# A change to a kernel

A Trainium2 kernel in raw Bass. Each change is traced through the code before it is run; then its result is given, and at the end why.

## The inputs

From the reference program:

~~~python
D_MODEL = 1024
BATCH = 1
SEQ = 2048
DEPTH = 1
CONV_WIDTH = D_MODEL // 2
CONV_KERNEL = 31
SSM_WIDTH = D_MODEL // 2
SSM_GROUP = 16
SSM_GROUPS = SSM_WIDTH // SSM_GROUP
SSM_STATE = 64
FFN_HIDDEN = ((8 * D_MODEL + 3 * 256 - 1) // (3 * 256)) * 256
IN_COLS = 2 * CONV_WIDTH + SSM_WIDTH + 2 * D_MODEL
N_MOD = 6
EPS = 1e-6
DT_MIN = 1e-3
DT_MAX = 1e-1
kernel_name = "hybrid_conv_s5_gated_block"
_drawn_inputs = setup_inputs
def setup_inputs(seed: int = 0) -> dict:
    key = jax.random.key(seed)
    ks = jax.random.split(key, 32)
    f32 = jnp.float32
    L, D, G, P, H = DEPTH, D_MODEL, SSM_GROUPS, SSM_STATE, SSM_GROUP
    def nrm(k, shape, fan_in):
        return jax.random.normal(k, shape, f32) * fan_in ** -0.5
    def gain(k, shape):
        return 1.0 + 0.05 * jax.random.normal(k, shape, f32)
    n_idx = jnp.arange(P, dtype=f32)
    a_re = -0.5 + 0.01 * jax.random.normal(ks[8], (L, G, P), f32)
    a_im = math.pi * n_idx[None, None, :] + 0.01 * jax.random.normal(ks[9], (L, G, P), f32)
    log_dt = jax.random.uniform(ks[10], (L, G), f32, math.log(DT_MIN), math.log(DT_MAX))
    return {
        "x": jax.random.normal(ks[0], (BATCH, SEQ, D), f32),
        "c": jax.random.normal(ks[1], (BATCH, D), f32),
        "w_ada": nrm(ks[2], (L, D, N_MOD * D), D) * 0.5,
        "b_ada": 0.02 * jax.random.normal(ks[3], (L, N_MOD * D), f32),
        "norm1_g": gain(ks[4], (L, D)),
        "w_in": nrm(ks[5], (L, D, IN_COLS), D),
        "conv_w": nrm(ks[6], (L, CONV_KERNEL, CONV_WIDTH), CONV_KERNEL),
        "conv_b": 0.02 * jax.random.normal(ks[7], (L, CONV_WIDTH), f32),
        "conv_ln_g": gain(ks[11], (L, CONV_WIDTH)),
        "conv_ln_b": 0.02 * jax.random.normal(ks[12], (L, CONV_WIDTH), f32),
        "conv_proj": nrm(ks[13], (L, CONV_WIDTH, D), CONV_WIDTH),
        "ssm_a_re": a_re,
        "ssm_a_im": a_im,
        "ssm_b_re": nrm(ks[14], (L, G, P, H), 2 * H),
        "ssm_b_im": nrm(ks[15], (L, G, P, H), 2 * H),
        "ssm_c_re": nrm(ks[16], (L, G, H, P), P),
        "ssm_c_im": nrm(ks[17], (L, G, H, P), P),
        "ssm_d": jax.random.normal(ks[18], (L, SSM_WIDTH), f32),
        "ssm_log_dt": log_dt,
        "ssm_glu": nrm(ks[19], (L, SSM_WIDTH, 2 * D), SSM_WIDTH),
        "w_out": nrm(ks[20], (L, D, D), D),
        "norm2_g": gain(ks[21], (L, D)),
        "w_ffn_in": nrm(ks[22], (L, D, 2 * FFN_HIDDEN), D),
        "w_ffn_out": nrm(ks[23], (L, FFN_HIDDEN, D), FFN_HIDDEN),
        "final_g": gain(ks[24], (D,)),
    }
def setup_inputs(seed=0):
    import zlib
    import numpy as np
    out = dict(_drawn_inputs(seed))
    spreads = {}
    factors = {'b_ada': 3.234,
     'norm1_g': 8.0,
     'conv_b': 8.0,
     'conv_ln_g': 8.0,
     'conv_ln_b': 25.82,
     'ssm_a_re': 64.0,
     'ssm_a_im': 64.0,
     'ssm_b_re': 64.0,
     'ssm_b_im': 64.0,
     'ssm_c_re': 64.0,
     'ssm_c_im': 64.0,
     'ssm_log_dt': 64.0,
     'norm2_g': 3.82}
    for name, (base, spread) in spreads.items():
        noise = np.random.default_rng([zlib.crc32(name.encode()), seed]).standard_normal(out[name].shape)
        drawn = base * np.exp(spread * noise) if base else spread * noise
        out[name] = __import__('jax').numpy.asarray(drawn.astype(out[name].dtype))
    for name, factor in factors.items():
        out[name] = (out[name] * factor).astype(out[name].dtype)
    return out
~~~

## The kernel

This version passes the check below. Parts that the changes do not touch are left out, as marked.

~~~python
from contextlib import ExitStack
import numpy as np
import concourse.bass as bass
from concourse import mybir
ALU = mybir.AluOpType
ACT = mybir.ActivationFunctionType
F32 = mybir.dt.float32
F32R = mybir.dt.float32r
BF16 = mybir.dt.bfloat16
I32 = mybir.dt.int32
P = 128
EPS = 1e-6
class Steps:
    def __init__(self, sem, stages):
        self.sem, self.at, self.names, self.next = sem, {}, dict(stages), {}
        total = 0
        for stage, names in stages:
# ... lines 18 to 22 left out
    def step(self, stage, name):
        want = self.names[stage][self.next[stage]]
        assert want == name, f"{stage}: {name} where {want} stands"
        self.next[stage] += 1
        return self.sem, 1
    def after(self, stage, name):
        return self.sem, self.at[stage, name]
    def finished(self):
        for stage, n in self.next.items():
            assert n == len(self.names[stage]), (stage, self.names[stage][n])
def build(nc, x, c, w_ada, b_ada, norm1_g, w_in, conv_w, conv_b, conv_ln_g, conv_ln_b, conv_proj,
          ssm_a_re, ssm_a_im, ssm_b_re, ssm_b_im, ssm_c_re, ssm_c_im, ssm_d, ssm_log_dt, ssm_glu,
          w_out, norm2_g, w_ffn_in, w_ffn_out, final_g, out):
    SEQ, D = x.shape[1], x.shape[2]
    TAPS, CW = conv_w.shape[1], conv_w.shape[2]
    G, NST, HG = ssm_b_re.shape[1:]
    FF = w_ffn_out.shape[1]
    SW = G * HG
    TB = 512
    NB = SEQ // TB
    TT = TB // P
    KD = D // P
    KC = CW // P
    KS = SW // P
    KF = FF // P
    T = P // HG
    NC = TB // T
# ... lines 50 to 54 left out
    HALF = D // 2
    ADA = 8
    SLABS = [(k, h, r) for h in range(2) for r in range(2) for k in range(2)]
# ... lines 58 to 90 left out
    NG = SEQ // (2 * TB)
    NPAIR = KF
# ... lines 93 to 95 left out
    KH = KD // 2
# ... lines 97 to 118 left out
    x_d, out_d = x[0], out[0]
# ... lines 120 to 126 left out
    with ExitStack() as ctx:
# ... lines 128 to 142 left out
        h_hi = place("h_hi", [P, KD, TB], F32R)
        h_lo = place("h_lo", [P, KD, TB], F32R)
# ... lines 145 to 150 left out
        ident = place("ident", [P, P])
# ... lines 152 to 154 left out
        zero1, eps1, half_pi, sign, nsign = (place(n, [P, 1], at=unit_at + 32 * i) for i, n in enumerate(
            ("zero1", "eps1", "half_pi", "sign", "nsign")))
        part128 = place("part128", [P, 1], at=unit_at + 352)
        ss, sd, rs, ss2, sd2, rs2 = (place(n, [P, TT], at=unit_at + 160 + 32 * i) for i, n in enumerate(
            ("ss", "sd", "rs", "ss2", "sd2", "rs2")))
        mod = place("mod", [P, 4 * KD])
        vt = place("vt", [P, 6 * KD + 3 * KD + 3 * KC])
        bmod, ng = vt[:, 0:6 * KD], vt[:, 7 * KD:9 * KD]
        cvec = vt[:, 9 * KD:].rearrange("p (a k) -> p a k", a=3)
        scale = [place(f"scale{n}", [P, KD]) for n in range(2)]
# ... lines 165 to 191 left out
        xs = place("xs", [P, TT, D])
# ... lines 193 to 214 left out
        stage = [[place(f"stage{kh}{c}", [P, KH, TB], at=h_at + (2 * kh + c) * 8192) for c in R2]
                 for kh in R2]
# ... lines 217 to 243 left out
        def early(at, end, *buffers):
            cursor[0] = at
            made = [place(*b) for b in buffers]
# ... lines 247 to 256 stand in the diff
        wm, = early(ms_at, end_kept, ("wm", [P, G, T, HG]))
        sv, jexp, jer, jei, b1, ptmp, modrow, zc, dvec, ddiag, zt, one_row, turns = early(
            mc_at, ms_at, ("sv", [P, 12, G]), ("jexp", [P, T + 1, G]), ("jer", [P, T + 1, G]),
            ("jei", [P, T + 1, G]), ("b1", [P, G, HG]), ("ptmp", [P, G, HG]), ("modrow", [4, HALF]),
            ("zc", [P, KD, 7]), ("dvec", [HG, G]), ("ddiag", [HG, G, HG]), ("zt", [P, P]),
            ("one_row", [P, 7]), ("turns", [P, 2]))
        kst, = early(ms_at, end_kept, ("kst", [HG, G, T, HG]))
        ada = [place(f"ada{s}", [P, KD // 2, HALF], at=a) for s, a in enumerate(
            (ync_at, ync_at + 8192, ync_at + 16384, ms_at, ms_at + 8192, turn_at, turn_at + 8192, h_at))]
        acc = place("acc", [P, D], at=spare_at)
        cact = vt[:, 6 * KD:7 * KD]
        ada_part = g2b
        bank = [ctx.enter_context(nc.psum_tensor(f"bank{i}", [P, 512], F32)) for i in range(8)]
        Z, Q = [0, 1, 2, 3], [4, 5, 6, 7]
        def sem(name):
            return ctx.enter_context(nc.semaphore(name))
        R = range
        norm_act = ["ns0", "ns1", "ns2", "ns3", "nsd"]
# ... lines 275 to 280 stand in the diff
        gl = lambda lo, hi: [f"gl{i}" for i in R(lo, hi)]
        TURN = [[0, 1, 2], [3, 4, 5], [6, 7], []]
        MADE = ["g1", "sh2", "sc2", "g2"]
        by_row = lambda b: MADE[b][0] == "g"
        ad = lambda b: ["ad0", "ad1"] if by_row(b) else ["ad0"]
        def pe_steps(b):
            ssm_in_ = lambda *ms: [f"us{m}" for m in ms]
# ... lines 288 to 301 left out
            names += ad(b) + [f"cp{m}" for m in R(KD)]
            for f in R(2):
                for j in R(KD // 2):
# ... lines 305 to 311 stand in the diff
            if b == 0:
                names = [f"us{m}" for m in R(KS)] + ["ug0"] + [f"wt{n}" for n in R(8)] + ["kr", "kt", "ug1", "ug2"]
                names += [f"kk{n}" for n in R(8)] + ["ka", "sk", "ck", "ug3"] + [f"S{q}" for q in R(NQ)]
            else:
                names = ["ug0", "us0", "us1", "ug1", "us2", "us3", "ug2"] + [f"S{q}" for q in R(NQ)] + ["ug3"]
# ... lines 317 to 320 left out
            sq_ = [f"sq{m}" for m in R(KC)]
            names += (["zb0"] + sq_ + ["zb1"] if b else ["zb0", "zb1"] + sq_) + norm_act[:TT] + ["lsd", "nsd"]
# ... lines 323 to 329 stand in the diff
        tiles_01 = [tm for t in R(TAPS) for tm in ((t, 0), (t, 1))]
        CONV = [[tiles_01[:10], tiles_01[10:24], tiles_01[24:] + tiles_23[:-14], tiles_23[-14:]]]
# ... lines 332 to 357 left out
        vec = Steps(sem("vector_done"), [("pro", ["nms", "nr"] + h_dve)] + [(b, dve_steps(b)) for b in R(NB)])
        def is_z(n):
            return n[0] in "uzh" or n[:2] in ("gl", "cp")
        plan, uses = {}, {i: [] for i in R(8)}
# ... lines 362 to 368 left out
        for st, names in [("pro", pe_pro)] + list(enumerate(pe_mix)):
            z = 0
            for n in names:
                if n[:2] == "oc" or n[0] == "v" or n in ("bx", "sums"):
                    continue
                if st != "pro" and n[0] == "h":
# ... lines 375 to 380 stand in the diff
                if (st, n) in plan:
                    uses[plan[st, n]].append((st, n))
            assert z % 4 == 0
        conv_bank = lambda m: bank[4 + m % 2]
        def reader(stage, n):
            if n[:2] in ("us", "gl", "zb", "ug", "wt", "kk", "ad") or n[0] in "SY":
# ... lines 387 to 401 left out
        xs_in = sem("xs_in")
        uz_out, u8_in, y_out, yz_in = ([sem(f"{n}{m}") for m in R(KS)] for n in ("uz_out", "u8_in", "y_out", "yz_in"))
        xr_in = [sem(f"xr_in{s}") for s in R(4)]
        x2_out = [sem(f"x2_out{s}") for s in R(4)]
# ... lines 406 to 424 left out
        outs = Steps(sem("outs_done"), [(g, i4("W") + i4("C11 sum", "C11 gated", "C11 rows") + i4("U2", "U3")
# ... lines 426 to 456 left out
            return KH2 * (len(SUMMED) * g + SUMMED.index(name)) + k + 1
        def low_count(g, name, k):
# ... lines 459 to 465 stand in the diff
        part_in = [sem(f"part_in{half}") for half in R2]
        part_scaled = sem("part_scaled")
# ... lines 468 to 471 left out
        pro_v = sem("prologue_vector")
# ... lines 473 to 476 left out
        mark = {}
        chunk_used = []
        for b, names in enumerate(pe_mix):
            chunk_used.append([tensor.after(b, n) for n in names if n[:2] in ("us", "gl", "ua", "ug", "oc")
                               or n in ("o03", "o13") or (n[:2] in ("cp", "za", "zb") and int(n[2]) % 2)])
# ... lines 482 to 485 left out
        def _(dve):
            v = nc.vector
            def link(ins, name=None):
                mark["n"] = mark.get("n", 0) + 1
                ins.then_inc(pro_v, 1)
                dve.wait_ge(pro_v, mark["n"])
                if name:
                    mark[name] = mark["n"]
# ... lines 494 to 515 left out
            def low(lo, src, hi, stage, step):
                v.tensor_tensor(lo, src, hi.bitcast(F32), ALU.subtract).then_inc(*vec.step(stage, step))
            def norm_mean(stage):
                dve.wait_ge(*scal.after(stage, "ns3"))
                v.tensor_scalar(ss[:], ss[:], 1.0 / D, EPS, ALU.mult, ALU.add).then_inc(*vec.step(stage, "nms"))
            def norm_root(stage):
                dve.wait_ge(*scal.after(stage, "nsd"))
                v.reciprocal(rs[:], sd[:]).then_inc(*vec.step(stage, "nr"))
            def norm_scale(stage):
                wait_self(stage, "nr")
                for i in R(TT):
                    v.tensor_scalar(xs[:, i, :], xs[:, i, :], rs[:, i:i + 1], None, ALU.mult)\
                        .then_inc(*vec.step(stage, f"nx{i}"))
            def h_split(stage, k):
                dve.wait_ge(*scal.after(stage, f"h{k}"))
                low(h_lo[:, k, :], bank[plan[stage, f"h{k}"]][:], h_hi[:, k, :], stage, f"hl{k}")
            def group_split(b, k):
                dve.wait_ge(*scal.after(b, f"h{k}"))
                name, j = ("B11", "B21")[k // KH], k % KH
                low(xc_lo[name][:, j, :], stage[k // KH][0][:, j, :], xc_hi[name][:, j, :], b, f"hl{k}")
            def scale_of(which):
                link(v.tensor_scalar(scale[which][:], mod[:, (2 * which + 1) * KD:(2 * which + 2) * KD],
# ... lines 538 to 545 stand in the diff
                _, half, rows = SLABS[n]
                sums = acc[:, half * HALF:(half + 1) * HALF]
                dve.wait_ge(ada_in[n % ADA], 16 * (n // ADA + 1))
                for j in R(KD // 2):
                    k = rows * KD // 2 + j
                    if k == 0:
                        link(v.tensor_scalar(sums, ada[n % ADA][:, j, :], cact[:, k:k + 1], None, ALU.mult))
                    else:
                        link(v.scalar_tensor_tensor(out=sums, in0=ada[n % ADA][:, j, :], scalar=cact[:, k:k + 1],
# ... lines 555 to 564 stand in the diff
            qr, qi, nr, den = (sv[:, n, :] for n in R(8, 12))
            dve.wait_ge(*scal.after("pro", "dt"))
            link(v.tensor_tensor(lg, dt, ar, ALU.mult))
            link(v.tensor_tensor(jexp[:], iota_f[:, 0:T + 1].unsqueeze(2).broadcast_to([P, T + 1, G]),
                                 lg.unsqueeze(1).broadcast_to([P, T + 1, G]), ALU.mult))
# ... lines 570 to 615 stand in the diff
            link(v.tensor_copy(bank[4][:], flat2(b1)))
# ... lines 617 to 622 stand in the diff
                link(v.tensor_tensor(part, second, by_h(jei[:, j, :]), ALU.mult))
                link(v.tensor_tensor(wm[:, :, s, :], wm[:, :, s, :], part, ALU.add), "wm" if s == T - 1 else None)
            dve.wait_ge(*tensor.after("pro", "v2"))
            link(v.tensor_copy(cwt[:].rearrange("p m t -> p (m t)"), bank[7][:, 0:KC * TAPS]), "cwt")
            link(v.tensor_scalar(ph, th, float(T), None, ALU.mult))
            reduce_angle(ph, ph, t0)
# ... lines 629 to 660 left out
            dve.wait_ge(*scal.after("pro", "m8"))
            link(v.tensor_copy(mag_k[:, :, 1:], mag_t[:].unsqueeze(2).broadcast_to([P, G, NC])))
            gated(0, 2)
            def x_sum(g, name):
# ... lines 665 to 676 left out
                if name == "T3":
                    dve.wait_ge(xsum_done, xsum_count(g, "T2"))
                    if g == 0:
                        wait_self(NB - 1, f"hl{KH - 1}")
                if name == "B22":
                    dve.wait_ge(xlo_done, xcount(g, "T1"))
                if name == "T4":
                    dve.wait_ge(xlo_done, xcount(g, "B21")) if g else wait_self(NB - 1, f"hl{KD - 1}")
# ... lines 685 to 689 left out
            def mixers(b, last=False):
# ... lines 691 to 711 left out
                def turned(q):
# ... lines 713 to 784 left out
                def channel_sum(dst, src, name):
                    sums = bank[4][:]
# ... lines 787 to 905 left out
            for q in R(N1):
# ... lines 907 to 909 left out
                sums = g < NG - 1 and n == NPAIR - 2
# ... lines 911 to 983 left out
            def combine(p, i):
# ... lines 985 to 987 left out
                def step(dst, x1, x2, op, name, after=None):
                    if after:
                        dve.wait_ge(*outs.after(g, f"{after}{i}"))
                    v.tensor_tensor(dst, x1, x2, op).then_inc(*outs.step(g, f"{name}{i}"))
                def rows_of(quarter_name, half, f, src, first):
                    cols = slice(f * HALF, (f + 1) * HALF)
# ... lines 994 to 1024 left out
            def final_over(g, half):
# ... lines 1026 to 1029 left out
                v.reciprocal(rs[:], sd[:]).then_inc(final_dve, 1)
# ... lines 1031 to 1037 left out
            def end_rows(n):
# ... lines 1039 to 1046 left out
                v.reciprocal(rs[:, part], sd[:, part]).then_inc(*end_dve.step(n, "over"))
# ... lines 1048 to 1068 left out
            for n, (lo_, hi_) in enumerate(ENDS):
# ... lines 1070 to 1072 left out
        @block.scalar
        def _(act):
            s = nc.scalar
# ... lines 1076 to 1087 stand in the diff
                    if i:
                        act.wait_ge(*scal.after(stage, f"ns{i - 1}"))
                    s.activation(junk[:], xs[:, i, :], ACT.Square, accum_out=ss[:, i:i + 1])\
                        .then_inc(*scal.step(stage, f"ns{i}"))
                act.wait_ge(*vec.after(stage, "nms"))
                s.activation(sd[:], ss[:], ACT.Sqrt).then_inc(*scal.step(stage, "nsd"))
            def h_staged(dst, src, k):
                return s.activation(dst, src, ACT.Identity, scale=scale[1][:, k:k + 1],
                                    bias=mod[:, 2 * KD + k:2 * KD + k + 1])
            def group_tile(b, k):
                act.wait_ge(*tensor.after(b, f"h{k}"))
                turned, kh, j = bank[plan[b, f"h{k}"]][:], k // KH, k % KH
                h_staged(stage[kh][0][:, j, :], turned, k).then_inc(*scal.step(b, f"hh{k}"))
                h_staged(xc_hi[("B11", "B21")[kh]][:, j, :], turned, k).then_inc(*scal.step(b, f"h{k}"))
# ... lines 1102 to 1132 stand in the diff
            def state_matrix():
                for n in R(8):
                    act.wait_ge(*tensor.after(0, f"wt{n}"))
                    s.activation(wm[:, 4 * n:4 * n + 4, :, :].rearrange("p g s h -> p (g s h)"),
                                 bank[plan[0, f"wt{n}"]][:], ACT.Copy).then_inc(*scal.step(0, f"wt{n}"))
                act.wait_ge(*scal.after(0, "wt7"))
                act.dma_start(wt_d, wm[:].rearrange("p g s h -> p g (s h)")).then_inc(wt_out, 16)
            def angle_turns():
                act.wait_ge(pro_v, mark["angles"])
# ... lines 1142 to 1146 left out
            def rotation_tables():
                act.wait_ge(pro_v, mark["kargs"])
                s.activation(cos_t[:], sin_t[:], ACT.Abs).then_inc(*scal.step(0, "ka"))
                act.wait_ge(*scal.after(0, "ka"))
                s.activation(sin_t[:], sin_t[:], ACT.Sin, scale=nsign[:, 0:1]).then_inc(*scal.step(0, "sk"))
                s.activation(cos_t[:], cos_t[:], ACT.Sin, scale=-1.0, bias=half_pi[:, 0:1]).then_inc(*scal.step(0, "ck"))
            def kernel_tiles():
                act.wait_ge(pro_v, mark["vm"])
# ... lines 1155 to 1161 left out
            def store_kernel(*steps):
                act.wait_ge(pro_v, mark["kst"])
# ... lines 1164 to 1173 left out
            def x_high(g, name):
# ... lines 1175 to 1180 left out
                s.activation(flat(xc_hi[name]), staged(g, name), ACT.Copy).then_inc(xhi_done, 1)
            def mixers(b, next_x, row, which, last=False):
                def ssm_input(m):
                    act.wait_ge(*tensor.after(b, f"us{m}"))
                    s.activation(uz[:, m, :, :].rearrange("p s c -> p c s"),
                                 bank[plan[b, f"us{m}"]][:].rearrange("p (c s) -> p c s", s=T), ACT.Copy)\
                        .then_inc(*scal.step(b, f"us{m}"))
                    act.wait_ge(*scal.after(b, f"us{m}"))
# ... lines 1189 to 1228 left out
                for q in R(NQ):
                    act.wait_ge(*tensor.after(b, f"S{q}"))
                    s.activation(wst[:, q * GQ:(q + 1) * GQ, 1:], bank[plan[b, f"S{q}"]][:]
                                 .rearrange("p (g k) -> p g k", g=GQ), ACT.Copy).then_inc(*scal.step(b, f"S{q}"))
# ... lines 1233 to 1402 left out
            def stage_rows(rp, n):
                half, cols = divmod(rp, 2)
# ... lines 1405 to 1490 left out
            def copy_m1(p, i):
# ... lines 1492 to 1495 left out
                s.activation(vsum[:, i, :], bank[OUT_BANKS[p % 2][i]][:], ACT.Copy).then_inc(v_copied, 1)
# ... lines 1497 to 1500 left out
            def final_stat(g, half, i):
                blk = 2 * g + half
                act.wait_ge(*outs.after(g, f"{('C12', 'C21')[half]} rows{i}"))
# ... lines 1504 to 1510 left out
            def second_squares(i):
                act.wait_ge(*outs.after(NG - 1, f"C22 rows{i}"))
# ... lines 1513 to 1516 left out
            def final_root(g, half):
                blk = 2 * g + half
                act.wait_ge(final_dve, 6 * blk + 1)
                s.activation(sd[:], ss[:], ACT.Sqrt).then_inc(final_act, 1)
            def end_rows(n):
                lo_, hi_ = ENDS[n]
                part = slice(lo_, hi_)
                for i in R(lo_, hi_):
                    act.wait_ge(*outs.after(NG - 1, f"C21 rows{i}"))
# ... lines 1526 to 1537 left out
                s.activation(sd[:, part], ss[:, part], ACT.Sqrt).then_inc(*end_act.step(n, "root"))
# ... lines 1539 to 1553 left out
            for n in R(N2):
# ... lines 1555 to 1559 left out
                if p == 0 and k == 8:
# ... lines 1561 to 1563 left out
                    act.dma_start(fgb[:], final_g.partition_broadcast(P)).then_inc(fg_in, 16)
# ... lines 1565 to 1581 left out
            def half_row(i):
# ... lines 1583 to 1585 left out
                s.activation(x3[0][i][:], x3[0][i][:], ACT.Copy, scale=rs[:, i:i + 1]).then_inc(half_rows, 1)
# ... lines 1587 to 1596 left out
        def _(pe):
            t = nc.tensor
            pe.wait_ge(consts, 7)
# ... lines 1600 to 1607 stand in the diff
                pe.wait_ge(ada_in[n % ADA], 16 * (n // ADA + 1))
# ... lines 1609 to 1631 stand in the diff
                    pe.wait_ge(*free)
            def transposes(stage, k):
                wait_bank(stage, f"h{k}")
                if k == 0:
                    pe.wait_ge(*(scal if stage == "pro" else vec).after(stage, f"nx{TT - 1}"))
                for i in R(TT):
# ... lines 1638 to 1657 stand in the diff
                for n in R(2):
                    for j in R(4):
                        ins = t.transpose(bank[4 + n][:, j * P:(j + 1) * P], cx[:, n, j, :], ident[:])
# ... lines 1661 to 1667 left out
            def kernel_tiles():
                pe.wait_ge(pro_v, mark["vm"])
# ... lines 1670 to 1680 left out
            def mixers(b, last=False):
# ... lines 1682 to 1686 left out
                def layer(name, ws, first_col, width, kt, xh, xl):
                    wait_bank(b, name)
                    hi = w_hi[ws][:].rearrange("p (k n) -> p k n", n=width)
                    lo = w_lo[ws][:].rearrange("p (k n) -> p k n", n=width)
# ... lines 1691 to 1696 stand in the diff
                def gates(*tiles):
                    for i in tiles:
                        layer(f"gl{i}", next_chunk(), 0, P, KD, h_hi, h_lo)
# ... lines 1700 to 1784 left out
                pe.wait_ge(*vec.after(b, f"ynl{KC - 1}"))
                def second_half(*tiles):
                    pe.wait_ge(rows2_act, 2 * TT + 1)
                    for k in tiles:
                        if k < 4:
                            pe.wait_ge(*vec.after(b, f"mt{KD - 1}"))
# ... lines 1791 to 1802 left out
                for f in R(2):
                    for j in R(KD // 2):
# ... lines 1805 to 1809 left out
                        for kk, i in by_banks if j == 0 else by_rows:
# ... lines 1811 to 1814 left out
                            cols = slice(i * P, (i + 1) * P)
# ... lines 1816 to 1835 left out
            def product(q, i):
# ... lines 1837 to 1851 left out
                for j in R(KH):
                    cols = slice(j * P, (j + 1) * P)
# ... lines 1854 to 1886 left out
            def out_tile(n, i):
# ... lines 1888 to 1892 left out
                cols = slice(i * P, (i + 1) * P)
# ... lines 1894 to 1913 left out
        def _(pool):
            g = nc.gpsimd
            g.memset(ident[:], 0.0).then_inc(consts, 1)
# ... lines 1917 to 1919 left out
            g.iota(iota_i[:], pattern=[[1, NC + 1]], base=0, channel_multiplier=0).then_inc(consts, 1)
# ... lines 1921 to 1923 left out
            g.memset(eps1[:], EPS).then_inc(x2_out[0], 1)
            g.memset(half_pi[:], float(np.pi / 2)).then_inc(x2_out[1], 1)
            g.memset(mean_w[:], 1.0 / CW).then_inc(x2_out[2], 1)
            g.memset(carry[:], 0.0).then_inc(x2_out[3], 1)
# ... lines 1928 to 1930 left out
            g.memset(one_row[:], 0.0).then_inc(ones_set, 1)
# ... lines 1932 to 1935 left out
            g.memset(sign[0:NST, :], -1.0).then_inc(cleared, 1)
            pool.wait_ge(ones_set, 1)
            g.memset(one_row[:, 3:4], 1.0).then_inc(ones_set, 1)
            g.memset(nsign[0:NST, :], 1.0).then_inc(consts, 1)
            g.tensor_copy(iota_f[:], iota_i[:]).then_inc(consts, 1)
            g.memset(part128[:], 1.0 / P).then_inc(cleared, 1)
            pool.wait_ge(*scal.after("pro", "cs"))
            pool.wait_ge(cleared, 3)
            def scale_part(part, k, half):
                cols = slice(half * HALF, (half + 1) * HALF)
                factor = (cact[:, k:k + 1] if k < KD else part128[:]).broadcast_to([P, HALF])
                pool.wait_ge(part_in[half], 16 * (NA * part + k + 1))
                if k == 0 and half == 0:
                    pool.wait_ge(*(tensor.after(part - 1, ad(part - 1)[-1]) if part else tensor.after("pro", "mt")))
                g.tensor_tensor((ada_part if k else acc)[:, cols], ada_part[:, cols], factor, ALU.mult)\
                    .then_inc(part_scaled, 1)
            def add_part(part, k, half):
                cols = slice(half * HALF, (half + 1) * HALF)
# ... lines 1954 to 1956 left out
                g.tensor_tensor(acc[:, cols], acc[:, cols], ada_part[:, cols], ALU.add).then_inc(part_added[half], 1)
# ... lines 1958 to 2004 left out
            for n in R(N2):
                i = n - (NP - 1) * KH2 - 3
                if 0 <= i < TT:
                    pool.wait_ge(hid_lo_done, low_count(NG - 1, "M5", KH2 - 1))
                    pool.wait_ge(fg_in, 16)
                    pool.wait_ge(*outs.after(NG - 1, f"C22 rows{i}"))
# ... lines 2011 to 2016 left out
                g.tensor_tensor(ow_lo[n % OW][:], fraw[n % 4][:, 0:HALF], ow_hi[n % OW][:].bitcast(F32), ALU.subtract)\
                    .then_inc(ow_lo_done, 1)
# ... lines 2019 to 2024 stand in the diff
            def load_small():
                for m in R(KC):
                    sp.dma_start(nat_w[m * TAPS:(m + 1) * TAPS, :], conv_w[0][:, m * P:(m + 1) * P])\
                        .then_inc(taps_in, 16)
                for n, (re, im) in enumerate(((ssm_c_re, ssm_c_im), (ssm_c_im, ssm_c_re))):
                    flat = lambda a: a[0].rearrange("g h p -> (g h) p").rearrange("(t q) p -> q t p", q=P)
                    sp.dma_start(cx[:, n, :, 0:NST], flat(re)).then_inc(cx_in, 16)
                    sp.dma_start(cx[:, n, :, NST:], flat(im)).then_inc(cx_in, 16)
                with nc.allow_non_contiguous_dma(reason="the skip's diagonal, 512 values"):
                    sp.dma_start(dvec[:], ssm_d[0].rearrange("(g h) -> h g", h=HG)).then_inc(dvec_in, 16)
                sp.wait_ge(cleared, 3)
                sp.dma_start(vk_d[:, :, 1, :], zt[:].unsqueeze(1).broadcast_to([P, G, P])).then_inc(zeros_in, 16)
# ... lines 2037 to 2067 left out
            for b in R(NB):
                ssm_user = [f"S{q}" for q in R(NQ)] + [f"Y{q}" for q in R(NQ) for _ in R(2)]
                def load_ssm(n):
                    if n >= SSM:
                        sp.wait_ge(*tensor.after(b, ssm_user[n - SSM]))
                    elif b:
                        sp.wait_ge(*tensor.after(b - 1, f"o1{TT - 1}"))
                        for i in R(TT):
                            sp.wait_ge(x2_out[i], 1 + 16 * 2 * b)
                    else:
                        sp.wait_ge(wt_out, 16)
                        sp.wait_ge(pro_v, mark["kargs"])
# ... lines 2080 to 2117 left out
            def load_rows(rp):
                if rp == 0:
                    for i in R(TT):
                        sp.wait_ge(x2_out[i], 1 + 16 * 2 * NB)
# ... lines 2122 to 2151 left out
            def load_quarter(g, name, j):
# ... lines 2153 to 2161 left out
                rows = slice((khalf * KH2 + lo_) * P, (khalf * KH2 + hi_) * P)
                cols = slice((2 * g + half) * TB, (2 * g + half + 1) * TB)
# ... lines 2164 to 2233 left out
~~~

## The check

Each version is built for the chip and then run in the instruction-level simulator with its race detector on. The run must end, and the outputs must be finite and agree with the reference within bounds. A version can fail by a data race, a semaphore race, a deadlock, NaN or inf, wrong values, a read of memory that it has not written, or a refusal by the build. The simulator fills memory that was never written with NaN and refuses most reads of bytes that still belong to an earlier tile. The race detector takes semaphore waits and drains, with what follows from them, as order. Queue order serves between TensorE's matmuls and transposes, except in the row-tile case below; on another engine it does not order a compute instruction's write after an earlier compute instruction's read, whatever the distance. It also counts as data races, when nothing orders them, two engines on one PSUM bank and 32-partition quadrant, reads included; two matmuls from different row tiles of one tiling mode into one bank and quadrant; and two Pool instructions in which different Q7 cores both read or both write the same 16 partitions, the cores being counted from each operand's start partition. A wait on an engine's compute instruction covers its earlier compute instructions. Most reads of SBUF or PSUM bytes last written under another tensor's name are refused, padding included.

## Change 1, to the kernel above

~~~diff
--- before.py
+++ after.py
@@ -247,10 +247,10 @@
             assert cursor[0] <= end, (buffers[0][0], cursor[0], end)
             return made
         nv_rows = 6 * KD + 3 * KD + 3 * KC
-        jarg, jtmp, nat_v, nat_a, nat_w, iota_i, iota_f, cx = early(
+        jarg, jtmp, nat_v, nat_a, nat_w, iota_i, iota_f, cx, nat_c = early(
             ssm_at, yn_at, ("jarg", [P, 2, T + 1, G]), ("jtmp", [P, T + 1, G]), ("nat_v", [nv_rows, P]),
             ("nat_a", [2 * G, P]), ("nat_w", [KC * TAPS, P]), ("iota_i", [P, NC + 1], I32),
-            ("iota_f", [P, NC + 1]), ("cx", [P, 2, 4, P]))
+            ("iota_f", [P, NC + 1]), ("cx", [P, 2, 4, P]), ("nat_c", [KD, P]))
         nat_b = early(tr_at, tr_at + 16384, ("nat_b0", [G, 2, NST, HG]), ("nat_b1", [G, 2, NST, HG]))
         vm, = early(ync_at, mc_at, ("vm", [P, G, T + 1, HG]))
         ktmp, = early(wst_at, spare_at, ("ktmp", [P, G, NC + 1]))
@@ -275,6 +275,7 @@
         norm_dve = ["nms", "nr", "nx0", "nx1", "nx2", "nx3"]
         h_steps = [f"h{k}" for k in R(KD)]
         h_act = [n for k in R(KD) for n in (f"hh{k}", f"h{k}")]
+        first_act = [n for k in R(KD) for n in ((f"hh{k}",) if k % 2 else (f"hh{k}", f"h{k}"))]
         h_dve = [f"hl{k}" for k in R(KD)]
         GY, GE = [9] + [8] * (NB - 1), [13] * NB
         pair = lambda p: (2 * p, 2 * p + 1)
@@ -305,7 +306,7 @@
                     names += [f"oc{f}{j}"] if j < KD // 2 - 1 else [f"o{f}{i}" for i in R(TT)]
                     names += [f"h{k}" for k in TURN[j]] if f == 0 else []
             return names
-        pe_pro = ["v1", "ada1", "v0", "ada3", "ada5", "ada6", "ada7", "sums", "mt"] + h_steps[0:4] + ["bx"] + h_steps[4:] + ["v2"]
+        pe_pro = ["vc", "v1", "v0", "ada1", "ada3", "bx", "ada5"] + h_steps[0:3] + ["sums", "ada7", "mt"] + h_steps[3:] + ["v2"]
         pe_mix = [pe_steps(b) for b in R(NB)]
         tensor = Steps(sem("tensor_done"), [("pro", pe_pro)] + list(enumerate(pe_mix)))
         def act_steps(b):
@@ -323,7 +324,7 @@
             names += ["zb2", "zb3"] + [f"{a}{m}" for m in R(KC) for a in ("sh", "si")]
             names += [f"zb{m}" for m in R(4, KD)] + ad(b)
             return names + [f"mh{m}" for m in R(KD)] + h_act
-        act_pro = ["cs", "dt"] + norm_act + [f"nx{i}" for i in R(TT)] + ["ej", "m8", "sj", "cj"] + h_act
+        act_pro = ["pre", "cs", "dt", "ej", "m8", "sj", "cj"] + norm_act + [f"nx{i}" for i in R(TT)] + first_act
         scal = Steps(sem("scalar_done"), [("pro", act_pro)] + [(b, act_steps(b)) for b in R(NB)])
         tile_taps = lambda m, lo=0, hi=TAPS: [(t, m) for t in R(lo, hi)]
         tiles_23 = [tm for t in R(TAPS) for tm in ((t, 2), (t, 3))]
@@ -375,6 +376,10 @@
                     plan[st, n] = 4 + int(n[1]) % 4
                 elif is_z(n) or n[:2] == "o0":
                     plan[st, n] = z % 4
+                    if st == "pro":
+                        plan[st, n] = z % 3
+                    elif st == 0 and n[:2] == "us":
+                        plan[st, n] = (z + 3) % 4
                     z += 1
                 if n in FIXED:
                     plan[st, n] = FIXED[n]
@@ -459,7 +464,7 @@
             return KH2 * (7 * g + OUT.index(name)) + k + 1
         def quarter_came(g, name, k):
             return quarter_in[name][k // 3], 16 * (g + 1)
-        vectors_in = sem("vectors_in")
+        vectors_in, c_in = sem("vectors_in"), sem("c_in")
         poles_in, log_dt_in, taps_in, bx_in, cx_in, dvec_in = (sem(n) for n in (
             "poles_in", "log_dt_in", "taps_in", "bx_in", "cx_in", "dvec_in"))
         zeros_in = sem("zeros_in")
@@ -538,8 +543,6 @@
                                      1.0, None, ALU.add))
                 link(v.tensor_tensor(scale[which][:], scale[which][:], ng[:, which * KD:(which + 1) * KD],
                                      ALU.mult), f"scale{which}")
-            dve.wait_ge(*tensor.after("pro", "v1"))
-            link(v.tensor_copy(vt[:], bank[1][:, 0:nv_rows]), "vt")
             dve.wait_ge(*scal.after("pro", "cs"))
             link(v.tensor_copy(zc[:, :, 3], cact), "zc")
             def slab_sum(n):
@@ -555,10 +558,9 @@
                                                     in1=sums, op0=ALU.mult, op1=ALU.add),
                              f"slab{n}" if j == 3 else None)
             slab_sum(0)
-            slab_sum(2)
-            norm_mean("pro")
-            slab_sum(4)
-            norm_root("pro")
+            dve.wait_ge(*tensor.after("pro", "v1"))
+            for cols in (slice(0, 6 * KD), slice(7 * KD, nv_rows)):
+                link(v.tensor_copy(vt[:, cols], bank[1][:, cols]), "vt")
             dve.wait_ge(*tensor.after("pro", "v0"))
             link(v.tensor_copy(sv[:, 0:2, :].rearrange("p a g -> p (a g)"), bank[0][:, 0:2 * G]))
             ar, ai, dt, th, lg, ph, t0, t1 = (sv[:, n, :] for n in R(8))
@@ -570,46 +572,36 @@
             link(v.tensor_tensor(th, dt, ai, ALU.mult))
             reduce_angle(th, th, t0)
             angles(jarg[:, 0, :, :], jarg[:, 1, :, :], jtmp[:], th, T + 1, "jargs")
-            dve.wait_ge(*tensor.after("pro", "sums"))
-            link(v.tensor_copy(modrow[:], bank[7][0:4, :]), "modrow")
-            dve.wait_ge(*tensor.after("pro", "mt"))
-            rows = lambda a: a.rearrange("p (r j) -> p r j", j=4)
-            link(v.tensor_tensor(rows(mod[:, 0:2 * KD]), bank[7][:, 0:16].rearrange("p (j r) -> p r j", j=4),
-                                 rows(bmod[:, 0:2 * KD]), ALU.add))
-            scale_of(0)
-            flat2 = lambda a: a[:].rearrange("p a b -> p (a b)")
+            link(v.tensor_tensor(t0, ar, ar, ALU.mult))
+            link(v.tensor_tensor(t1, ai, ai, ALU.mult))
+            link(v.tensor_tensor(den, t0, t1, ALU.add))
+            link(v.reciprocal(den, den))
+            slab_sum(2)
             dve.wait_ge(*scal.after("pro", "cj"))
             link(v.tensor_tensor(jer[:], jexp[:], jer[:], ALU.mult))
             link(v.tensor_tensor(jei[:], jexp[:], jei[:], ALU.mult))
             e_r, e_i = jer[:, 1, :], jei[:, 1, :]
             link(v.tensor_scalar(nr, e_r, -1.0, None, ALU.add))
-            h_split("pro", 0)
-            link(v.tensor_tensor(t0, ar, ar, ALU.mult))
-            link(v.tensor_tensor(t1, ai, ai, ALU.mult))
-            h_split("pro", 1)
-            link(v.tensor_tensor(den, t0, t1, ALU.add))
-            link(v.reciprocal(den, den))
-            h_split("pro", 2)
             link(v.tensor_tensor(t0, nr, ar, ALU.mult))
             link(v.tensor_tensor(t1, e_i, ai, ALU.mult))
-            h_split("pro", 3)
             link(v.tensor_tensor(qr, t0, t1, ALU.add))
             link(v.tensor_tensor(qr, qr, den, ALU.mult))
-            h_split("pro", 4)
             link(v.tensor_tensor(t0, e_i, ar, ALU.mult))
             link(v.tensor_tensor(t1, nr, ai, ALU.mult))
-            h_split("pro", 5)
             link(v.tensor_tensor(qi, t0, t1, ALU.subtract))
             link(v.tensor_tensor(qi, qi, den, ALU.mult))
-            h_split("pro", 6)
-            h_split("pro", 7)
+            slab_sum(4)
+            norm_mean("pro")
             def by_h(a):
                 return a.unsqueeze(2).broadcast_to([P, G, HG])
+            flat2 = lambda a: a[:].rearrange("p a b -> p (a b)")
             grouped = lambda i: bank[i][:].rearrange("p (g h) -> p g h", h=HG)
             first, second, part = grouped(4), grouped(5), grouped(6)
             dve.wait_ge(*tensor.after("pro", "bx"))
             link(v.tensor_tensor(b1[:], first, by_h(qr), ALU.mult))
             link(v.tensor_tensor(ptmp[:], first, by_h(qi), ALU.mult))
+            norm_root("pro")
+            slab_sum(6)
             link(v.tensor_tensor(part, second, by_h(qi), ALU.mult))
             link(v.scalar_tensor_tensor(out=flat2(b1), in0=bank[6][:], scalar=sign[:, 0:1], in1=flat2(b1),
                                         op0=ALU.mult, op1=ALU.add))
@@ -617,6 +609,21 @@
             link(v.tensor_tensor(second, second, by_h(qr), ALU.mult))
             link(v.scalar_tensor_tensor(out=bank[5][:], in0=bank[5][:], scalar=sign[:, 0:1], in1=flat2(ptmp),
                                         op0=ALU.mult, op1=ALU.subtract))
+            dve.wait_ge(*tensor.after("pro", "ada7"))
+            link(v.tensor_copy(modrow[:], bank[7][0:4, :]), "modrow")
+            dve.wait_ge(*tensor.after("pro", "mt"))
+            rows = lambda a: a.rearrange("p (r j) -> p r j", j=4)
+            link(v.tensor_tensor(rows(mod[:, 0:2 * KD]), bank[7][:, 0:16].rearrange("p (j r) -> p r j", j=4),
+                                 rows(bmod[:, 0:2 * KD]), ALU.add))
+            scale_of(0)
+            for k in R(KD):
+                if k % 2:
+                    dve.wait_ge(*scal.after("pro", f"hh{k}"))
+                    turned = bank[plan["pro", f"h{k}"]][:]
+                    link(v.tensor_scalar(turned, turned, scale[0][:, k:k + 1], mod[:, k:k + 1], ALU.mult, ALU.add))
+                    low(h_lo[:, k, :], turned, h_hi[:, k, :], "pro", f"hl{k}")
+                else:
+                    h_split("pro", k)
             for s in R(T):
                 j = T - 1 - s
                 link(v.tensor_tensor(wm[:, :, s, :], first, by_h(jer[:, j, :]), ALU.mult))
@@ -1076,12 +1083,24 @@
             def load_xs(src, row, tiles=R(TT)):
                 for i in tiles:
                     act.dma_start(xs[:, i, :], src[bass.ds(row + i * P, P), :]).then_inc(xs_in, 16)
+            act.dma_start(nat_c[:], c[0].rearrange("(k p) -> k p", p=P)).then_inc(c_in, 16)
+            act.wait_ge(x2_out[1], 1)
+            s.activation(sd[:, 0:1], half_pi[:], ACT.Silu).then_inc(*scal.step("pro", "pre"))
+            for n, src in enumerate((ssm_a_re[0], ssm_a_im[0])):
+                for half in R(2):
+                    act.dma_start(nat_a[n * G:(n + 1) * G, half * NST:(half + 1) * NST], src).then_inc(poles_in, 16)
+            act.dma_start(sv[:, 2, :], ssm_log_dt[0].partition_broadcast(P)).then_inc(log_dt_in, 16)
+            act.wait_ge(*tensor.after("pro", "vc"))
+            act.wait_ge(*scal.after("pro", "pre"))
+            s.activation(cact, bank[2][:, 0:KD], ACT.Silu).then_inc(*scal.step("pro", "cs"))
             for n, (row, src) in enumerate(((6 * KD, c[0]), (0, b_ada[0]), (7 * KD, norm1_g[0]), (8 * KD, norm2_g[0]),
                                             (9 * KD, conv_b[0]), (9 * KD + KC, conv_ln_g[0]),
                                             (9 * KD + 2 * KC, conv_ln_b[0]))):
                 k = src.shape[0] // P
                 act.dma_start(nat_v[row:row + k, :], src.rearrange("(k p) -> k p", p=P)).then_inc(vectors_in, 16)
-            load_xs(x_d, 0)
+            for n in R(2):
+                for a in R(2):
+                    act.dma_start(nat_b[n][:, a, :, :], (ssm_b_re, ssm_b_im)[(n + a) % 2][0]).then_inc(bx_in, 16)
             def norm_stats(stage, n_loads):
                 act.wait_ge(xs_in, n_loads)
                 for i in R(TT):
@@ -1102,31 +1121,22 @@
             def h_tile(stage, k, which):
                 act.wait_ge(*tensor.after(stage, f"h{k}"))
                 turned = bank[plan[stage, f"h{k}"]][:]
-                for dst, step in ((h_hi[:, k, :], f"hh{k}"), (turned, f"h{k}")):
+                for dst, step in ((h_hi[:, k, :], f"hh{k}"), (turned, f"h{k}"))[:1 if stage == "pro" and k % 2 else 2]:
                     s.activation(dst, turned, ACT.Identity, scale=scale[which][:, k:k + 1],
                                  bias=mod[:, 2 * which * KD + k:2 * which * KD + k + 1])\
                         .then_inc(*scal.step(stage, step))
-            for n, src in enumerate((ssm_a_re[0], ssm_a_im[0])):
-                for half in R(2):
-                    act.dma_start(nat_a[n * G:(n + 1) * G, half * NST:(half + 1) * NST], src).then_inc(poles_in, 16)
-            act.dma_start(sv[:, 2, :], ssm_log_dt[0].partition_broadcast(P)).then_inc(log_dt_in, 16)
-            for n in R(2):
-                for a in R(2):
-                    act.dma_start(nat_b[n][:, a, :, :], (ssm_b_re, ssm_b_im)[(n + a) % 2][0]).then_inc(bx_in, 16)
             act.wait_ge(consts, 7)
-            act.wait_ge(pro_v, mark["vt"])
-            s.activation(cact, cact, ACT.Silu).then_inc(*scal.step("pro", "cs"))
             act.wait_ge(log_dt_in, 16)
             s.activation(sv[:, 2, :], sv[:, 2, :], ACT.Exp).then_inc(*scal.step("pro", "dt"))
-            norm_stats("pro", 64)
-            act.wait_ge(*vec.after("pro", "nr"))
-            for i in R(TT):
-                s.activation(xs[:, i, :], xs[:, i, :], ACT.Copy, scale=rs[:, i:i + 1]).then_inc(*scal.step("pro", f"nx{i}"))
             act.wait_ge(pro_v, mark["jargs"])
             s.activation(jexp[:], jexp[:], ACT.Exp).then_inc(*scal.step("pro", "ej"))
             s.activation(mag_t[:], sv[:, 4, :], ACT.Exp, scale=float(T)).then_inc(*scal.step("pro", "m8"))
             s.activation(jei[:], jarg[:, 0, :, :], ACT.Sin).then_inc(*scal.step("pro", "sj"))
             s.activation(jer[:], jarg[:, 1, :, :], ACT.Sin, bias=half_pi[:, 0:1]).then_inc(*scal.step("pro", "cj"))
+            norm_stats("pro", 64)
+            act.wait_ge(*vec.after("pro", "nr"))
+            for i in R(TT):
+                s.activation(xs[:, i, :], xs[:, i, :], ACT.Copy, scale=rs[:, i:i + 1]).then_inc(*scal.step("pro", f"nx{i}"))
             act.wait_ge(pro_v, mark["scale0"])
             for k in R(KD):
                 h_tile("pro", k, 0)
@@ -1600,8 +1610,12 @@
             def turn_rows_in(n, src, dst):
                 rows = src.shape[0]
                 t.transpose(dst[:, 0:rows], src[:], ident[0:rows, 0:rows]).then_inc(*tensor.step("pro", f"v{n}"))
+            pe.wait_ge(c_in, 16)
+            t.transpose(bank[2][:, 0:KD], nat_c[:], ident[0:KD, 0:KD]).then_inc(*tensor.step("pro", "vc"))
             pe.wait_ge(vectors_in, 7 * 16)
             turn_rows_in(1, nat_v, bank[1])
+            pe.wait_ge(poles_in, 64)
+            turn_rows_in(0, nat_a, bank[0])
             pe.wait_ge(pro_v, mark["zc"])
             def modulation_rows(n):
                 kind, half, rows = SLABS[n]
@@ -1609,23 +1623,8 @@
                 for j in R(KD // 2):
                     k, r = rows * KD // 2 + j, 2 * kind + half
                     ins = t.matmul(bank[7][0:4, :], zc[:, k, 3 - r:7 - r], ada[n % ADA][:, j, :],
-                                   start=(n == 1 and j == 0), stop=False)
+                                   start=(n == 1 and j == 0), stop=(n == 7 and j == KD // 2 - 1))
                 ins.then_inc(*tensor.step("pro", f"ada{n}"))
-            modulation_rows(1)
-            pe.wait_ge(poles_in, 64)
-            turn_rows_in(0, nat_a, bank[0])
-            modulation_rows(3)
-            for n in R(5, 8):
-                modulation_rows(n)
-            for r, name in enumerate(("slab2", "slab4")):
-                pe.wait_ge(pro_v, mark[name])
-                ins = t.matmul(bank[7][0:4, :], one_row[:, 3 - r:7 - r], acc[:, r * HALF:(r + 1) * HALF], start=False,
-                               stop=r == 1)
-            ins.then_inc(*tensor.step("pro", "sums"))
-            pe.wait_ge(pro_v, mark["modrow"])
-            for j in R(4):
-                ins = t.transpose(bank[7][:, 4 * j:4 * j + 4], modrow[:, j * P:(j + 1) * P], ident[0:4, 0:4])
-            ins.then_inc(*tensor.step("pro", "mt"))
             def wait_bank(stage, name):
                 free = bank_free(stage, name)
                 if free:
@@ -1638,20 +1637,30 @@
                     ins = t.transpose(bank[plan[stage, f"h{k}"]][:, i * P:(i + 1) * P], xs[:, i, k * P:(k + 1) * P],
                                       ident[:])
                 ins.then_inc(*tensor.step(stage, f"h{k}"))
-            for k in R(4):
+            def parameter_rows():
+                pe.wait_ge(bx_in, 64)
+                for n in R(2):
+                    turned = bank[4 + n][:].rearrange("p (g h) -> p g h", h=HG)
+                    for h in R(HG):
+                        ins = t.transpose(turned[:, :, h], nat_b[n][:, :, :, h].rearrange("g a p -> g (a p)"),
+                                          ident[0:G, 0:G])
+                ins.then_inc(*tensor.step("pro", "bx"))
+            modulation_rows(1)
+            modulation_rows(3)
+            parameter_rows()
+            modulation_rows(5)
+            for k in R(3):
                 transposes("pro", k)
-            pe.wait_ge(bx_in, 64)
-            for n in R(2):
-                turned = bank[4 + n][:].rearrange("p (g h) -> p g h", h=HG)
-                for h in R(HG):
-                    ins = t.transpose(turned[:, :, h], nat_b[n][:, :, :, h].rearrange("g a p -> g (a p)"),
-                                      ident[0:G, 0:G])
-            ins.then_inc(*tensor.step("pro", "bx"))
-            for k in R(4, KD):
-                transposes("pro", k)
-            pe.wait_ge(taps_in, 16 * KC)
-            pe.wait_ge(pro_v, mark["scale0"])
-            turn_rows_in(2, nat_w, bank[7])
+            for r, name in enumerate(("slab2", "slab6")):
+                pe.wait_ge(pro_v, mark[name])
+                ins = t.matmul(bank[7][0:4, :], one_row[:, 3 - r:7 - r], acc[:, r * HALF:(r + 1) * HALF], start=False,
+                               stop=False)
+            ins.then_inc(*tensor.step("pro", "sums"))
+            modulation_rows(7)
+            pe.wait_ge(pro_v, mark["modrow"])
+            for j in R(4):
+                ins = t.transpose(bank[7][:, 4 * j:4 * j + 4], modrow[:, j * P:(j + 1) * P], ident[0:4, 0:4])
+            ins.then_inc(*tensor.step("pro", "mt"))
             def state_matrix():
                 pe.wait_ge(pro_v, mark["cwt"])
                 pe.wait_ge(cx_in, 64)
@@ -1691,6 +1700,12 @@
                     for k in R(kt):
                         if b == 0 and name == "us0":
                             pe.wait_ge(*vec.after("pro", f"hl{k}"))
+                            if k + 3 < KD:
+                                transposes("pro", k + 3)
+                        if b == 0 and name == "us1" and k == 0:
+                            pe.wait_ge(taps_in, 16 * KC)
+                            pe.wait_ge(pro_v, mark["scale0"])
+                            turn_rows_in(2, nat_w, bank[7])
                         ins = three(bank[plan[b, name]][:], hi[:, k, first_col:first_col + P],
                                     lo[:, k, first_col:first_col + P], xh[:, k, :], xl[:, k, :], k == 0, k == kt - 1)
                     ins.then_inc(*tensor.step(b, name))
@@ -2019,6 +2034,9 @@
         @block.sync
         def _(sp):
             for n, (kind, half, rows) in enumerate(SLABS):
+                if n == 3:
+                    for i in R(TT):
+                        sp.dma_start(xs[:, i, :], x_d[i * P:(i + 1) * P, :]).then_inc(xs_in, 16)
                 col = kind * D + half * HALF
                 sp.dma_start(ada[n % ADA][:], ada_d[:, rows * KD // 2:(rows + 1) * KD // 2, col:col + HALF])\
                     .then_inc(ada_in[n % ADA], 16)
~~~

### Trace

1. Hunks in order.
 - Early buffers: `nat_c` [KD, P] joins the `ssm_at` group.
 - Step lists: `first_act`; `pe_pro` gains `vc`, loses `ada6`, and is reordered with `v2` last; `act_pro` gains `pre` and is reordered.
 - Bank plan: prologue `h` tiles use `z % 3`; stage 0 `us` uses `(z + 3) % 4`.
 - Semaphore `c_in`.
 - DVE: `vt` copied in two pieces, slab 6 moved here, pole arithmetic moved, `modrow` and `scale0` later, odd `h` tiles finished in PSUM.
 - ACT: `c` loaded first, `pre` and `cs` early, exponentials and sines before the norm, `xs` loads removed.
 - PE: `vc`, new prologue order; `h3` to `h7` move inside layer `us0`; `v2` moves to the head of `us1`.
 - Sync queue: four `xs` loads before slab 3.

2. Space. `nat_c` adds 512 bytes per partition to a group of about 9.5 KiB. The bounds `ssm_at` and `yn_at` are left out, so no sum can be formed.

3. Is `pre` safe? It reads `half_pi` after `act.wait_ge(x2_out[1], 1)`, which `g.memset(half_pi...)` raises. It writes `sd[:, 0:1]`. The later Sqrt into `sd` follows `act.wait_ge(*scal.after("pro", "pre"))`. Closed by that wait.

4. Who writes `cact`? `nat_c` arrives with `c_in` 16, PE waits for it and transposes into `bank[2][:, 0:8]`, ACT waits `vc` and writes `vt[:, 48:56]`. The DVE copies cover `0:6 * KD` and `7 * KD:nv_rows`, so neither overwrites it. DVE waits `cs` before `zc` and before slab 0. The columns partition correctly.

5. Slabs. Even n is kind 0, odd n kind 1. Slabs 0 and 2 complete half 0 of `acc`; slabs 4 and 6 complete half 1. PE waits `slab2` for r=0 and `slab6` for r=1. Slabs 1, 3, 5, 7 go through `zc` to rows 2 and 3. Start is at n=1, j=0, and stop is the last matmul of slab 7, issued after the sums. DVE waits `ada7`, which covers `sums` and the earlier groups, before reading bank 7. The transposes `mt` wait `modrow`. The sums close.

6. Banks of the prologue. `h0` to `h7` take 0, 1, 2, 0, 1, 2, 0, 1. Could `h0` to `h2` overwrite `v0`, `v1` and `vc` before they are read? `transposes("pro", 0)` waits `nx3`; that follows `nr`, which DVE issues after both copies and their `link` waits. ACT's read of bank 2 for `cs` is also earlier than `nx3` on ACT. Stage 0: `us0` takes bank 3, unused by the listed prologue tiles; `us1`, `us2`, `us3` take 0, 1, 2, last held by `h6`, `h7`, `h5`. `us0` has already waited for `hl7` before its last matmul, so those are free.

7. The interleave in `us0`. At k=0 PE waits `hl0`, then makes `h3` in bank 0; `h0`'s reader is done. At k=4 it waits `hl4` and makes `h7` in bank 1, whose former tile is `h4`. At k=5, `k + 3 < KD` is false. At k=7 only `hl7` is awaited. Is there a cycle among the printed waits? `hl3` needs `h3`, which needs `hl0` only. It advances. What `us0`'s weight chunk waits for is left out.

8. Odd tiles. ACT writes `h_hi` under `hh1`; DVE waits `hh1`, then rewrites the bank in place, and `link` waits before `low` reads it. `first_act` omits `h1`, `h3`, `h5`, `h7`, matching `[:1 if stage == "pro" and k % 2 else 2]`. ACT's read of the bank is finished by `hh`. Closed.

9. The norm chain: does the new order wait in a circle? ACT makes `cj` before the norm; DVE makes `jargs` before it waits `cj`. `bx` precedes `h0` on PE and DVE waits `bx` before `norm_root`. ACT makes `nsd` after `nms`, which DVE gives before the `bx` wait. PE's `sums` waits `slab6`, issued after `norm_root`. No cycle appears. The four `xs` loads still bring `xs_in` to 64.

10. Now the counting of `tensor`. It is one semaphore for all stages: `Steps(sem("tensor_done"), [("pro", pe_pro)] + list(enumerate(pe_mix)))`. `at` gives positions over that list, and `step` returns an increment of 1 whatever the name. `next` is kept per stage, so its assertion sees the order inside a stage, not between stages. `pe_pro` has 20 names: `vc`, `v1`, `v0`, `ada1`, `ada3`, `bx`, `ada5` (7), `h0` to `h2` (10), `sums`, `ada7`, `mt` (13), `h3` to `h7` (18), `v2`. That list holds 19, not 20: 18 and then `v2` at 19. The first stage 0 step, expected to be `us0`, is therefore 20.

11. What order does PE increment in? Inside `layer("us0")` the transposes bring the value to 18 with `h7`. After the k loop `ins.then_inc(*tensor.step(b, name))` raises it to 19 under the name `us0`. Only then does `layer("us1")` reach `if b == 0 and name == "us1" and k == 0` and call `turn_rows_in(2, nat_w, bank[7])`, which raises it to 20 under the name `v2`. The per-stage assertions pass, since `v2` is last in its stage and `us0` stands in its own. The full `pe_steps` list is left out, but `us0` makes `h3` to `h7`, which stage `pro` requires before `v2`, so `us0`'s increment always precedes that of `v2`.

12. Who relies on `v2`? DVE: `dve.wait_ge(*tensor.after("pro", "v2"))`, value 19, then `v.tensor_copy(cwt..., bank[7][:, 0:KC * TAPS])`. Value 19 is met by the last matmul of `us0`. The transpose into bank 7 is issued after it and may additionally be held by `pe.wait_ge(taps_in, 16 * KC)`. Is it ordered by another route? Between `hl7` and this copy DVE runs the `wm` loop with only `pro_v` links, its own increments. Nothing carries PE's `v2` to DVE. PE's wait on `scale0` orders only earlier DVE work before the transpose.

13. So TensorE's write to bank 7 and VectorE's read of the same columns are unordered. In time the `wm` loop may well let the transpose finish first, so values could come out right; the order is nevertheless missing. The Trainium skill's PSUM page also demands semaphore guarding by bank and quadrant between engines, because simultaneous access collides. ACT's wait for `us0`, value 20, is merely late by one instruction and harmless.

14. Weighing. The missing edge at `cwt` is present on every schedule, and a detector that orders by wait values sees a PE write and a DVE read of bank 7 with nothing between. The increments all come from one in-order engine, so it is a data race rather than a semaphore race. A hidden weight dependency could matter, but nothing printed shows one. The forecast is a data race on bank 7.

Verdict before the run: it fails with a data race (chance of passing: 10 in 100).

### Result

The version failed with a data race.

~~~text
PsumBankConflict: PSUM bank conflict (core 0): DVE READ(bank7) and the earlier PE WRITE(bank7) both use PSUM bank 7, partitions 0-31, and nothing orders them: the earlier instruction is PE instruction #114 and engine DVE is only synchronized with PE instructions through #113.
Prior Instruction I-8976 :  PE Matmult wait:S[prologue_vector]>=61 out=[dt.float32@bank7_set:[[512, 128], [1, 124]]] in=[dt.float32@ident_68_set:[[128, 124], [1, 124]], dt.float32@nat_w_201_set:[[128, 124], [1, 128]]] start_tensor_calc=True stop_tensor_calc=True is_transpose=True tile_size=(128, 128) tile_position=(0, 0)  update:S[tensor_done]++1
Current Instruction I-449 : DVE TensorCopy wait:S[tensor_done]>=19 out=[dt.float32@cwt_88_set:[[124, 128], [1, 124]]] in=[dt.float32@bank7_set:[[512, 128], [1, 124]]]  update:S[prologue_vector]++1
~~~

## Trying a fix

Steps 10 to 12 found this fault. The DVE TensorCopy into `cwt` waits `tensor_done` at 19, which `us0` supplies as PE instruction #113. The write of bank 7 from `nat_w` is #114, and its own increment makes 20.

~~~diff
--- before.py
+++ after.py
@@ -1703,5 +1703,5 @@
                             if k + 3 < KD:
                                 transposes("pro", k + 3)
-                        if b == 0 and name == "us1" and k == 0:
+                        if b == 0 and name == "us0" and k == kt - 1:
                             pe.wait_ge(taps_in, 16 * KC)
                             pe.wait_ge(pro_v, mark["scale0"])
~~~

`h7` is made at k = 4 and brings `tensor_done` to 18. The `nat_w` transpose, now at k = 7 of `us0`, makes 19, and the end of `us0` makes 20, as `Steps` counts them. It interrupts the accumulation in bank 3 as `h4` to `h7` do, but writes bank 7. Its waits `taps_in` and `scale0` need nothing from `us0` in printed lines. The main risk is a later fault in left-out code that the first report hid. Chance of passing: 77 in 100.

The patched version passed the check.

The pass confirms that the transpose now owns the `v2` count and that the first report hid no later fault that the check finds; it was not run on a chip. The patch cures the fault by restoring issue order. `us0`'s last matmuls and increment now wait for `taps_in`, so the overlap of that load with the end of `us0` is given up. Another place would be to list `v2` after `us0` in stage 0 and have DVE wait there, but lookups of `v2` in left-out lines might need mending too.

## Why change 1 failed

A wait on a shared counting semaphore covers only the increments issued up to its value, whatever names `Steps` gives them. This follows from the code's counting; the PSUM page asks for semaphores by bank and quadrant. Before the change, `turn_rows_in(2, nat_w, bank[7])` ended the prologue, ahead of every stage 0 step.

On a chip nothing would hold the copy back, so stale taps or a collision are possible. The DVE `wm` loop stands before the copy and may hide it; not run.

The trace in hindsight. Step 11 decided it, and step 12 found the unprotected reader. One false count: step 10 says "`pe_pro` has 20 names"; it holds 19, as the same step goes on to correct. The result bears out the inference in step 11 about the order of the two increments, made with part of `pe_steps` left out. The pass of the patched version settles, for the check, the space doubt of step 2 and the unseen weight waits of step 7.

To carry over. When an instruction moves across another that increments the same counting semaphore, recount the increments in true issue order over all stages; an assertion that checks names within one stage does not see a swap between stages.
